# A change to a kernel

A Trainium2 kernel in raw Bass. Each change is traced through the code before it is run; then its result is given, and at the end why.

## The inputs

From the reference program:

~~~python
D_MODEL = 2048
BATCH = 1
SEQ = 256
DEPTH = 1
POOL_WIDTH = 1024
POOL_GROUPS = 4
POOL_WINDOWS = (2, 4, 8, 16)
POOL_GROUP_DIM = POOL_WIDTH // POOL_GROUPS
CONF_WIDTH = 1024
CONF_KERNEL = 31
SCONV_WIDTH = 1024
SCONV_KERNEL = 3
N_BRANCH = 3
OFF_POOL = POOL_WIDTH
OFF_CONF = OFF_POOL + 2 * CONF_WIDTH
OFF_SCONV = OFF_CONF + 3 * SCONV_WIDTH
D_IN = OFF_SCONV + N_BRANCH * D_MODEL
D_FF = 5504
FFN_KERNEL = 3
EPS = 1e-6
DEPTH_2 = 2
GRID_W = 64
CTX_LEN = 256
HD = 64
H_A = 8
D_A = H_A * HD
H_B = 12
HKV_B = 4
D_B = H_B * HD
KV_B = HKV_B * HD
H_C = 6
NOPE_C = 128
ROPE_DIM = 64
QK_C = NOPE_C + ROPE_DIM
V_C = 128
D_C = H_C * V_C
Q_LORA = 768
KV_LORA = 512
D_MIX = D_A + D_B + D_C
N_IN = 3 * D_A + D_B + 2 * KV_B + Q_LORA + KV_LORA + ROPE_DIM + D_MIX
NA_ROWS = 8
NA_COLS = 16
SW_WINDOW = 128
SW_BLOCK = 128
Q_BLOCK = 128
ROPE_BASE = 10000.0
ADA_SCALE = 0.5
NEG_INF = -1e30
_drawn_inputs = setup_inputs
def setup_inputs(seed=0):
    out = dict(first_inputs(seed))
    for name, value in second_inputs(seed + 1).items():
        if name != "x":
            out[name + "_2"] = value
    return out
def setup_inputs(seed=0):
    import zlib
    import numpy as np
    out = dict(_drawn_inputs(seed))
    spreads = {}
    factors = {'gate_b': 8.0,
     'pool_scale': 2.673,
     'conf_conv_b': 4.894,
     'conf_ln_g': 3.374,
     'conf_ln_b': 8.0,
     'ctx_2': 3.242,
     'norm_w_2': 8.0,
     'b_ada_2': 8.0,
     'qn_a_2': 8.0,
     'kn_a_2': 8.0,
     'rpb_a_2': 8.0,
     'qn_b_2': 8.0,
     'kn_b_2': 8.0,
     'sink_b_2': 8.0,
     'qa_norm_2': 8.0,
     'kva_norm_2': 8.0,
     'w_qb_2': 4.386,
     'qn_c_2': 8.0,
     'kn_c_2': 8.0}
    for name, (base, spread) in spreads.items():
        noise = np.random.default_rng([zlib.crc32(name.encode()), seed]).standard_normal(out[name].shape)
        drawn = base * np.exp(spread * noise) if base else spread * noise
        out[name] = __import__('jax').numpy.asarray(drawn.astype(out[name].dtype))
    for name, factor in factors.items():
        out[name] = (out[name] * factor).astype(out[name].dtype)
    return out
~~~

## The kernel

This version passes the check below. Parts that the changes do not touch are left out, as marked.

~~~python
from contextlib import ExitStack
import numpy as np
import concourse.bass as bass
from concourse import mybir
F32 = mybir.dt.float32
F32R = mybir.dt.float32r
ALU = mybir.AluOpType
ACT = mybir.ActivationFunctionType
AX_X = mybir.AxisListType.X
P = 128
D = 2048
S = 256
KD = D // P
EPS = 1e-6
SLOTS = 8
HI_SLOTS = 4
QW = 8 * P
# ... lines 18 to 21 left out
LATE = 3
# ... lines 23 to 32 left out
FF_CH = D_FF // P
FF_GROUP = 8
FF_GROUPS = FF_CH // FF_GROUP
FF_REST = FF_CH - FF_GROUPS * FF_GROUP
FF_K = 3
LAYERS = 2
# ... lines 39 to 43 left out
SW_WINDOW = 128
GRID_W = 64
NA_ROWS, NA_COLS = 8, 16
NEG = -1e30
# ... lines 48 to 55 stand in the diff
    out = [dict(pre=[], mods=[], rows=[], fold=[], add=[]) for _ in range(n)]
    for t, (nq, m) in list(enumerate(zip(quarters, mods), 0)):
        if t == 0 and before:
            for _ in range(before):
                out[0]["pre"].append((pos, a))
                if a % 8 == 7:
                    for lag, what in zip(lags, ("rows", "fold", "add")):
                        out[min(lag, n - 1)][what].append(a // 8)
                pos, a = pos + 1, a + 1
        out[t].update(pos=pos, cpos=cpos, nq=nq)
        pos += nq
        cpos += nq
        for _ in range(m):
            out[t]["mods"].append((pos, a))
            if a % 8 == 7:
# ... lines 71 to 77 stand in the diff
Z_SPLIT = [(2, 6, 8), (4, 5, 7)]
Z_BEFORE = 0
# ... lines 80 to 104 stand in the diff
for _name, _nq, _nt in PHASES:
    Q0[_name], T0[_name] = _q, _t
    _q, _t = _q + _nq, _t + _nt
NQ = _q
def _banks():
    banks, free, last = [], [], {}
    for name, _, nt in PHASES:
        for t in range(nt):
            ts = len(banks)
            b = ts % 2 if name[:2] in ("za", "zb") else (ts + 2 * (name == "out0")) % BANKS
            if name == "mix" and t >= BANKS:
                b += BANKS
            banks.append(b)
# ... lines 118 to 122 left out
for _l in range(LAYERS):
    CHUNKS.update({Q0[f"kvb{_l}"] + _i: KV_LORA // P for _i in range(12)})
    CHUNKS.update({Q0[f"qb{_l}"] + _i: Q_LORA // P for _i in range(9)})
CHUNKS.update({Q0["ffn_rest"] + 4 * FF_REST + _i: FF_REST for _i in range(16)})
def _converted():
    of = []
    for name, nq, _ in PHASES:
        own = set()
        if name == "ffn":
            own = {FFN_AT[g] + pos for g in range(FF_GROUPS) for e in FFN_WEAVE[g] for pos, _ in e["mods"]}
# ... lines 133 to 140 stand in the diff
NC = len(SQ)
C0 = {name: next(c for c, s in enumerate(SQ) if s >= Q0[name]) for name, _, _ in PHASES}
FFN_C = 3 * KD
def used(s, d):
    return P * CHUNKS.get(s, 8) if isinstance(d, int) and d == 0 else QW
PARAMS = [("norm1_g", KD), ("norm2_g", KD), ("gate_b", 3 * KD), ("pool_scale", KB),
          ("conf_w", KB * CONF_K), ("conf_b", KB), ("ln_g", KB), ("ln_b", KB), ("sconv_w", KB * SCONV_K),
          ("ffn_w", FF_CH * 2 * FF_K), ("final_g", KD), ("norm_w", LAYERS * KD), ("b_ada", LAYERS * 3 * KD), ("cvec", KD * 2),
          ("qn_a", LAYERS), ("kn_a", LAYERS), ("qn_b", LAYERS), ("kn_b", LAYERS),
          ("qa_norm", LAYERS * 6), ("kva_norm", LAYERS * 4), ("qn_cn", LAYERS), ("qn_cr", LAYERS),
          ("kn_cn", LAYERS), ("kn_cr", LAYERS), ("sink", LAYERS * H_B)]
PO = {}
_o = 0
for _name, _n in PARAMS:
# ... lines 155 to 160 left out
for _name, _n in CONSTS:
# ... lines 162 to 165 left out
for _l in range(LAYERS):
# ... lines 167 to 183 left out
def build(nc, stream, xT, ctxT, params, consts, natten, out):
# ... lines 185 to 189 left out
    def region(name, size):
        at[name] = top[0]
        top[0] += (size + 31) // 32 * 32
        assert top[0] <= nc.sbuf_usable_end, (name, top[0], nc.sbuf_usable_end)
    def sb(name, shape, dt, where, off=0):
        return nc.alloc_sbuf_tensor_at(name, [P] + list(shape), dt, offset=at[where] + off)
    region("raw", SLOTS * QW * 4)
    region("whi", HI_SLOTS * QW * 4)
    region("x", KD * 2 * S * 4)
    region("hcat", KD * 4 * S * 4)
    region("q", 38 * KIB)
# ... lines 201 to 207 stand in the diff
    region("halves_r", P * 4)
    raw = sb("raw", [SLOTS, QW], F32, "raw")
    wlo = sb("wlo", [SLOTS, QW], F32R, "raw")
    whi = sb("whi", [HI_SLOTS, QW], F32R, "whi")
    X = sb("X", [KD, 2 * S], F32, "x")
    hcat = sb("hcat", [KD, 4 * S], F32R, "hcat")
# ... lines 214 to 216 left out
    qkv = sb("qkv", [12, 2 * S], F32, "q")
# ... lines 218 to 242 left out
    hfull = sb("hfull", [2, 2, S], F32, "q", 28 * KIB)
    crow = sb("crow", [2 * QW], F32, "q", 0)
    row_product = sb("row_product", [2, QW], F32, "q", 8 * KIB)
# ... lines 246 to 252 stand in the diff
    sq = sb("sq", [4, 2 * S], F32, "work", 0)
    sq_hi = sb("sq_hi", [4, 2 * S], F32R, "work", 0)
    halves_r = sb("halves_r", [P], F32R, "halves_r")
# ... lines 256 to 275 left out
    with ExitStack() as ctx:
        psum = ctx.enter_context(nc.psum_tensor("psum", [P, 8, 512], F32))
        def sem(name):
            return ctx.enter_context(nc.semaphore(name))
        raw_in = [sem(f"raw_in{i}") for i in range(SLOTS)]
# ... lines 281 to 331 left out
        gate0_mods = sem("gate0_mods")
# ... lines 333 to 379 left out
        def job(name, srcs, n, width, scale=(), cat=(), after=None, roped=False, eps=EPS, at_=None, pairs=None):
# ... lines 381 to 394 left out
        JOBS_OF = {}
# ... lines 396 to 461 left out
        def projections(name, l):
            w = chunks_w(l)
            tiles_, items = [], {}
            def at_(u, *item):
                items.setdefault(u, []).append(item)
            def heads_at(js, tile0):
                for n, j in enumerate(js):
                    t = tile0 + n
                    lag = 3 if l and name == "a" else 2
                    at_(t + lag, "sum", j, 0, 1)
# ... lines 472 to 476 left out
            if name in "ab":
                nt = 12 if name == "a" else 10
                nq_, nv_ = (4, 4) if name == "a" else (6, 2)
                for t in range(nt):
                    tiles_.append((Q0[f"{name}{l}"] + 2 * t, 2, 8, hcat, 0, w if t < nq_ else 2 * S, qkv, t))
                heads_at(JOBS_OF[f"{name}{l}"], 0)
                for n, v in enumerate(VTS_OF[f"{name}{l}"]):
# ... lines 484 to 490 stand in the diff
                    tiles_.append((Q0[f"qb{l}"] + t, 1, 6, hcat, 10, w, cqk, QROPE + t // 3 if t % 3 == 0 else 2 * (t // 3) + t % 3 - 1))
                k0, v0, q0_ = 11, 17, 23
                ckv, cq = JOBS_OF[f"ckv{l}"][0], JOBS_OF[f"cq{l}"][0]
                at_(4, "sq", ckv, 0, 4, 3)
                at_(5, "sum", ckv, 0, 4)
                at_(5, "fin", ckv)
                for m in range(5):
                    at_(6 + m, "cat", ckv, m)
                at_(9, "sq", cq, 0, 3, 7)
                at_(10, "sum", cq, 0, 3)
                at_(k0, "sq", cq, 3, 6, 10)
                at_(k0 + 1, "sum", cq, 3, 6)
                at_(k0 + 1, "fin", cq)
# ... lines 504 to 556 left out
        def pair_of(l, kind, c, qt):
            q0 = P * qt
            ctx_q = qt >= 2
            k0, nk = (S, S) if ctx_q else (0, 2 * S)
# ... lines 561 to 611 left out
        def _(sp):
            def x_piece(i):
                n = KD // X_PIECES
                sp.dma_start(X[:, n * i:n * i + n, 0:S], xT[:, n * i:n * i + n, :]).then_inc(x_in[i], 16)
            def first(n):
                sp.wait_ge(weights_used, n + 1)
                sp.dma_start(raw[:, n, :], stream[n]).then_inc(raw_in[n], 16)
# ... lines 619 to 634 left out
            def load(n0, i):
                for k in range(SLOTS):
# ... lines 637 to 640 left out
                    sp.dma_start(raw[:, k, :], src).then_inc(raw_in[k], 16)
            n = SLOTS
            while n < NQ:
# ... lines 644 to 650 left out
                else:
                    sp.wait_ge(weights_used, n + 1)
                    w = used(n, 0)
                    sp.dma_start(raw[:, n % SLOTS, 0:w], stream[n][:, 0:w]).then_inc(raw_in[n % SLOTS], 16)
                    n += 1
            done = [(0, 4), (4, 8), (8, 12), (12, 15), (15, 16)]
            for a, b in done:
                sp.wait_ge(x_tile, XT["out1"] + b)
                sp.dma_start(out[:, a:b, :], X[:, a:b, 0:S]).then_inc(out_done, 16)
            sp.wait_ge(out_done, 16 * len(done))
        @block.scalar
        def _(act):
            def hi(c, d=0):
# ... lines 664 to 666 left out
                slot = s % SLOTS
                act.wait_ge(raw_in[slot], 16 * (s // SLOTS + 1) + 16 // SLOTS * d)
                act.wait_ge(weights_used, (SQ[c - HI_SLOTS] + SLOTS if c >= HI_SLOTS else HI_SLOTS + c) + d + 1)
                n = used(s, d)
                act.activation(whi[:, c % HI_SLOTS, 0:n], raw[:, slot, 0:n], ACT.Copy).then_inc(hi_ready, 1)
# ... lines 672 to 676 left out
            def squares(j, a, b):
                J = jobs[j]
                if J["name"] in SPLIT:
# ... lines 680 to 683 left out
                    act.activation(sq_hi[:, i + 1, 0:J["width"]], sq[:, i, 0:J["width"]], ACT.Copy).then_inc(sq_split, 1)
                    return
                for m in range(a, b):
                    ap, _, p0, p1 = J["srcs"][m]
# ... lines 688 to 691 left out
                    act.activation(sq[p0:p1, n % 4, 0:J["width"]], ap, ACT.Square).then_inc(sq_ready, 1)
# ... lines 693 to 696 left out
            def cat_hi_part(J, m):
                _, parts, cat, k = J["cat"][m]
# ... lines 699 to 706 left out
            def run_job(j):
                J = jobs[j]
# ... lines 709 to 714 left out
            def piece(n, nb, cat, k, c0):
                act.wait_ge(piece_ready, n + nb + 1)
                act.activation(pick(cat, k, c0, c0 + S), tmp[:, n % 2, 0:S], ACT.Copy).then_inc(piece_hi, 1)
            def of_tile(func, dst, bank, s, d, no, nb, bias=0.0, width=S, scale=1.0, c0=0, done=sig_ready):
                act.wait_ge(weights_used, s + d + SLOTS + 1)
                act.wait_ge(sig_used, no + nb + 1)
# ... lines 721 to 774 left out
            for k in range(16):
                hi(C0["pool"] + k + AHEAD)
                if k % 2 == 1:
                    t = k // 2
                    act.wait_ge(weights_used, Q0["pool"] + k + SLOTS + 1)
# ... lines 780 to 799 left out
            for k in range(2):
                hi(C0["mix"] + k + AHEAD)
                act.wait_ge(weights_used, Q0["mix"] + k + SLOTS + 1)
# ... lines 803 to 850 left out
            def y_hi(l, g):
# ... lines 852 to 856 left out
                act.activation(hcat[:, at:at + b - a, 0:chunks_w(l)], X[:, a:b, 0:chunks_w(l)], ACT.Copy).then_inc(ycat_hi, 1)
# ... lines 858 to 873 left out
            def ffn(weave_, c0, cb, n, g=0, at_=None, wide=None):
                for t, e in enumerate(weave_):
                    if wide is not None and 0 < t <= 2 * n:
                        ts = T0["ffn"] + 32 * wide + t - 1
                        act.wait_ge(weights_used, SQ[c0 + weave_[t - 1]["cpos"] + 1] + SLOTS + 1)
                        act.wait_ge(psum_free, BANKS + ts - 1)
                        act.activation(tmp[:, (t - 1) % 2, S:2 * S], psum[:, BANK[ts], S:2 * S], ACT.Copy).then_inc(up_right, 1)
# ... lines 881 to 928 left out
            def projected(name, l):
                tiles_, items = projections(name, l)
# ... lines 931 to 939 left out
            def for_heads(todo, first, l):
                for it in sorted(todo, key=lambda it: it[0] not in ("sq", "csq")):
                    if it[0] == "fin":
                        root(it[1])
                    elif it[0] == "csq":
                        n, C = it[1], csqs[it[1]]
                        if n == CSQS * l:
                            ckv = jobs[JOBS_OF[f"ckv{l}"][0]]
                            act.wait_ge(cat_lo, ckv["cat0"] + len(ckv["cat"]))
                        if C["psum"]:
                            act.wait_ge(weights_used, tiles_of_c[l][C["tile"]][0] + SLOTS + 1)
# ... lines 951 to 954 left out
                        act.activation(csq[:, n % 4, 0:C["width"]], C["src"], ACT.Square).then_inc(csq_ready, 1)
# ... lines 956 to 991 left out
            def gate(l, z):
                name, t = Z_TILE[l][z]
                of_tile(ACT.Tanh, tmp, BANK[T0[name] + t], SQ[C0[name] + 2 * t + 1], 0, SIG[f"z{l}"] + z, 0,
                        width=chunks_w(l), scale=0.5)
# ... lines 996 to 1013 left out
            for l in range(LAYERS):
# ... lines 1015 to 1020 left out
                for m in range(KD // 2):
                    pair(JOBS_OF[f"hx{l}"][0], m)
                    if l and m == 0:
                        act.wait_ge(x_tile, XT["out0"] + KD + 1)
                        act.wait_ge(rsq_used, RS["out0"] + KD + 1)
# ... lines 1026 to 1054 left out
                for t, e in enumerate(OUT_WEAVE):
                    for k in range(2 if t < KD - 1 else 1):
                        hi(C0["out0"] + 2 * t + k + AHEAD)
                    act.wait_ge(x_tile, XT["out0"] + t + 1)
                    act.wait_ge(rsq_used, RS["out0"] + t + 1)
# ... lines 1060 to 1064 left out
        def _(vec):
            def fence():
                vec.drain()
            def stage(name):
                vec.drain().then_inc(vector_stage, 1)
            def lo(c, d=0, dc=None):
# ... lines 1071 to 1073 left out
                slot = s % SLOTS
# ... lines 1075 to 1078 left out
            def tile_done(s, d):
                vec.wait_ge(weights_used, s + d + SLOTS + 1)
            def axpy(dst, src, scalar):
                return vec.scalar_tensor_tensor(dst, src, scalar, dst, ALU.mult, ALU.add)
            def cat_lo_part(J, m):
                ap, parts, cat, k = J["cat"][m]
# ... lines 1085 to 1093 left out
            def deviation(j):
                J = jobs[j]
# ... lines 1096 to 1110 left out
            def cat_chunk(j, m):
                J = jobs[j]
                if m < len(J["cat"]):
                    ap, parts, cat, k = J["cat"][m]
# ... lines 1115 to 1128 left out
            def pair(j, m, between=None):
                _, c = jobs[j]["pairs"]
# ... lines 1131 to 1361 left out
            def mean_squares(l, g):
                n, bank = 6 * l + g, col_bank(g)
                nb = 4 if g < 3 else chunks_w(l) // P
# ... lines 1365 to 1370 left out
                if g < 3:
                    own, other = psum[:, bank, 0:8], kpe_sum.unsqueeze(1).to_broadcast([P, 2, 4])
                else:
                    own, other = psum[:, bank, 32:40], psum[:, bank, 40:48].rearrange("p (h b) -> p h b", h=2)[:, :, 0:nb]
# ... lines 1375 to 1377 left out
                own = own.rearrange("p (h b) -> p h b", h=2)[:, :, 0:nb]
                vec.tensor_tensor(st, own, other, ALU.add).then_inc(col_used, 1)
# ... lines 1380 to 1456 left out
            def ffn(weave_, c0, q0, t0, cb, block0, n, g=0, at_=None, wide=None):
                for t, e in enumerate(weave_):
# ... lines 1459 to 1492 left out
                    elif n < FF_GROUP or wide == FF_GROUPS - 2:
# ... lines 1494 to 1501 left out
                if t == 0:
                    deviation(JOBS_OF["norm2"][0])
                    vec.drain().then_inc(norm2_rst, 1)
# ... lines 1505 to 1510 stand in the diff
                if m >= 0 and m % 2 == 1:
                    pair(JOBS_OF["hc0"][0], m // 2)
            def last_extra(t):
                if t == 0:
                    pair(JOBS_OF["hc0"][0], KD // 2)
            ffn(REST_WEAVE, C0["ffn_rest"], Q0["ffn_rest"], T0["ffn_rest"], 0, 0, FF_REST, at_=rest_extra)
            for g in range(FF_GROUPS):
                ffn(FFN_WEAVE[g], C0["ffn"] + FFN_C * g, Q0["ffn"] + FFN_AT[g], T0["ffn"] + 32 * g,
# ... lines 1519 to 1535 stand in the diff
                w, i = jobs[j]["width"], 2 * (split_no(j) % 2)
                vec.wait_ge(sq_split, split_no(j) + 1)
                vec.tensor_tensor(sq_hi[:, i, 0:w], sq[:, i, 0:w], sq_hi[:, i + 1, 0:w].bitcast(F32),
                                  ALU.subtract).then_inc(sq_ready, 1)
            def projected(name, l):
                tiles_, items = projections(name, l)
# ... lines 1542 to 1549 stand in the diff
                    if nq == 2:
                        lo(SQ.index(s) + 1 + AHEAD)
                    w, dst, j = tiles_[u][5:8]
                    for it in items[u]:
                        if it[0] == "sqlo" and not low_by_pool(it[1]):
                            square_low(it[1])
                    tile_done(s + nq - 1, 0)
# ... lines 1557 to 1652 left out
            def z_beside(kind, l, carry):
# ... lines 1654 to 1658 left out
                for s in range(4 * n):
# ... lines 1660 to 1669 left out
                    if s < len(carry):
                        for_heads(carry[s], l, over=True)
                    if s == 1:
# ... lines 1673 to 1678 stand in the diff
            def gate_col(c, j):
                return ada_t[:, c, j:j + 1] if isinstance(j, int) else ada_t[:, c, bass.ds(j, 1)]
            for l in range(LAYERS):
# ... lines 1682 to 1685 left out
                def last_context():
                    tile_done(Q0["out0"] + OUT_WEAVE[-1]["pos"] + 1, 0)
                    xj = X[:, KD - 1, S:2 * S]
                    vec.scalar_tensor_tensor(xj, psum[:, 5, 0:S], ada_t[:, 1, 3 * KD - 1:3 * KD], xj, ALU.mult, ALU.add)
                    vec.drain().then_inc(x_tile, 1)
                    stage("out0")
# ... lines 1692 to 1750 left out
                def row_products(e):
                    for pos, a in e["mods"]:
# ... lines 1753 to 1756 left out
                        vec.wait_ge(raw_in[s % SLOTS], 16 * (s // SLOTS + 1))
# ... lines 1758 to 1771 left out
                else:
                    gains(1)
                    vec.wait_ge(crow_in, 16)
                    for t, e in enumerate(OUT_WEAVE):
                        row_products(e)
                        if t:
                            lo(C0["out0"] + 2 * t + AHEAD - 1)
                        lo(C0["out0"] + 2 * t + AHEAD)
                        s = Q0["out0"] + e["pos"] + 1
                        out_tile(0, t, BANK[T0["out0"] + t], s, 0)
                        vec.drain().then_inc(x_tile, 1)
        @block.tensor
# ... lines 1784 to 1790 stand in the diff
                    pe.wait_ge(lo_ready, s + q + d + 1)
                    if ready:
                        ready(q)
                    for k in range(nch):
                        kk = (k0 + 8 * q + k) % KD
                        h, l_ = weight(s + q, P * k)
# ... lines 1797 to 1803 stand in the diff
                            last.then_inc(weights_used, 1 + (len(rows) if q == nq - 1 else 0))
                        if beside_ and k % 4 == 3:
                            beside_(2 * q + k // 4)
            def wide_tile(s, d, ts, td, c0, k0=0, ready=None):
                pe.wait_ge(psum_free, FREE[ts] + td)
                for q in range(2):
                    pe.wait_ge(lo_ready, s + q + d + 1)
                    if ready:
                        ready(q)
                    for k in range(8):
                        last = wide_chunk(s + q, BANK[ts], c0, k, (k0 + 8 * q + k) % KD, q == 0 and k == 0, q == 1 and k == 7)
                    last.then_inc(weights_used, 1)
            def wide_chunk(s, bank, c0, k, kk, first, last):
# ... lines 1817 to 1833 left out
            def mod_quarters(mods, q0, d):
                for m, (pos, a) in enumerate(mods):
                    s, q = q0 + pos, a % 8
                    if m % 2 == 0:
                        for s_ in (q0 + pos_ for pos_, _ in mods[m:m + 2]):
                            pe.wait_ge(raw_in[s_ % SLOTS], 16 * (s_ // SLOTS + 1) + 16 // SLOTS * d)
# ... lines 1840 to 1851 left out
            def first_two(name, ready):
                s, t, width = C0[name], T0[name], S
# ... lines 1854 to 1887 left out
            def sums(j, a, b):
                J = jobs[j]
# ... lines 1890 to 1901 left out
                for m in range(a, b):
                    _, sel, p0, p1 = J["srcs"][m]
# ... lines 1904 to 1910 left out
            def cat_ready(j):
                J = jobs[j]
                pe.wait_ge(cat_lo, J["cat0"] + len(J["cat"]))
            pe.sem_inc(weights_used, SLOTS)
# ... lines 1915 to 1927 left out
            tile(C0["conf"] + 2, 0, T0["conf"] + 1, 0, hcat, S, 2 * S, S,
                 beside_=lambda n: sums(JOBS_OF["norm1"][0], 4 * n, 4 * n + 4))
# ... lines 1930 to 1950 left out
            def branch(name, cat, c0, loff, k0):
                def body(i):
                    for t in range(8):
                        s, ts = C0[name] + 24 * i + 3 * t, T0[name] + 16 * i + 2 * t
# ... lines 1955 to 1972 left out
            wide_tile(C0["wo"], 0, T0["wo"], 0, S, ready=lambda q: pe.wait_ge(piece_lo, PIECE["acc"] + 8 * q + 8 + 2))
# ... lines 1974 to 1978 left out
            def down_tile(s, d, ts, td, nch):
                pe.wait_ge(psum_free, FREE[ts] + td)
# ... lines 1981 to 1984 left out
            def late(q0, d, t0, td, nch, ready, halved):
                for first in (True, False):
                    if not first:
                        ready()
                    for t in range(LATE):
                        if first:
                            pe.wait_ge(psum_free, t0 + t + td + 1)
# ... lines 1992 to 2004 left out
            def ffn(weave_, c0, q0, t0, cb, block0, n, g=0, at_=None, first=None, wide=False, group=None):
                def ready(k):
                    pe.wait_ge(piece_lo, FF_GROUP * g + (PIECE["ffn"] + cb + k + 2))
                dc, td = FFN_C * g, 32 * g
# ... lines 2009 to 2030 left out
            for g_ in range(FF_GROUPS):
                if g_ == 1:
                    pe.wait_ge(h2_lo, KD)
                ffn(FFN_WEAVE[g_], C0["ffn"] + FFN_C * g_, Q0["ffn"] + FFN_AT[g_], T0["ffn"] + 32 * g_,
                    FF_REST + FF_GROUP * g_, FFN_BLOCK[g_], FF_GROUP,
                    at_=JOBS_OF["hc0"][0] if g_ == FF_GROUPS - 2 else None, wide=0 < g_ < FF_GROUPS - 1, group=g_)
            def projected(name, l):
                tiles_, items = projections(name, l)
                first = T0[f"{name}{l}"]
                for u, (s, nq, nch, cat, k0, w) in enumerate(t[0:6] for t in tiles_):
                    if u == 1 and PAIRS_OF[f"{name}{l}"][0]:
                        pe.wait_ge(o_used, PAIRS_OF[f"{name}{l}"][0])
                    for_heads(items[u], first, l)
                    ready = None
                    if name == "a" and l and u == 4:
                        ready = lambda q: pe.wait_ge(h_lo, jobs[JOBS_OF["hc1"][0]]["pair0"] + 4 * q + 4 + 2)
                    if name == "c" and u == 11:
# ... lines 2048 to 2056 stand in the diff
                    if it[0] == "sum":
                        sums(it[1], it[2], it[3])
                    elif it[0] == "col":
                        n, C = it[1], csqs[it[1]]
# ... lines 2061 to 2066 left out
                        for b in range(C["width"] // P):
# ... lines 2068 to 2140 left out
            def z_beside(kind, l, carry):
                name, us = f"z{kind}{l}", PAIRS_OF[f"{kind}{l}"]
                at = beside(kind, l)
                def slot(s):
                    if s < len(carry):
                        for_heads(carry[s], T0[f"{kind}{l}"], l)
                    if s == 2:
                        pe.wait_ge(vt_used, VTS_OF[f"{kind}{l}"][-1] + 1)
                        pe.wait_ge(vector_stage, STAGE[f"{kind}{l}"])
# ... lines 2150 to 2157 stand in the diff
                pe.wait_ge(sq_ready, J["src0"] + 1)
                pe.wait_ge(rsq_ready, RS["out0"] + KD)
                for b in range(2):
                    pe.matmul(psum[:, 6, b:b + 1], racc[:, 0, P * b:P * b + P], ones[:, 0:1], start=True, stop=False)
# ... lines 2162 to 2170 left out
            def last_out0(c, quarters=(0, 1), between=None):
                s, bank = C0["out0"] + OUT_WEAVE[-1]["cpos"], 5 if c else BANK[T0["out0"] + KD - 1]
                if not c:
                    pe.wait_ge(psum_free, FREE[T0["out0"] + KD - 1])
# ... lines 2175 to 2188 left out
            def out_chunks(l, t, a, b, rows=()):
                s, ts, w = C0[f"out{l}"] + 2 * t, T0[f"out{l}"] + t, chunks_w(l)
                dst = psum[:, BANK[ts], 0:w]
                if a == 0:
                    pe.wait_ge(psum_free, FREE[ts])
                for kk in range(a, b):
                    if kk in (a, 8):
                        pe.wait_ge(lo_ready, s + kk // 8 + 1)
                    if kk in [first for first, _ in YCAT]:
                        pe.wait_ge(ycat_lo, len(YCAT) * l + sum(first <= kk for first, _ in YCAT))
                    if rows and kk == KD - 1:
                        pe.wait_ge(gate_mods, rows[-1][1] + 1)
# ... lines 2201 to 2210 left out
                    if kk % 8 == 7:
                        last.then_inc(weights_used, 1 + (len(rows) if kk == KD - 1 else 0))
            for l in range(LAYERS):
# ... lines 2214 to 2262 left out
                for t, e in enumerate(OUT_WEAVE):
                    if t < 2:
                        out_chunks(l, t, Y_EARLY, KD, rows=e["mods"])
                    elif t < KD - 1:
                        tile(C0["out0"] + e["cpos"], 0, T0["out0"] + t, 0, hcat, 0, 2 * S, w, k0=Y_PLACE,
                             rows=e["mods"], rows_made=gate_mods)
# ... lines 2269 to 2271 left out
        def _(pool):
            def piece(n, nb, cat, k, c0, loff):
                pool.wait_ge(piece_hi, n + nb + 1)
                pool.tensor_tensor(pick(cat, k, c0 + loff, c0 + loff + S), tmp[:, n % 2, 0:S],
                                   pick(cat, k, c0, c0 + S).bitcast(F32), ALU.subtract).then_inc(piece_lo, 1)
# ... lines 2277 to 2327 left out
            pool.dma_start(X[:, :, S:2 * S], ctxT).then_inc(ctx_in, 16)
# ... lines 2329 to 2355 left out
            pool.wait_ge(weights_used, Q0["wo"] + 31 + SLOTS + 1)
# ... lines 2357 to 2385 left out
            for l in range(LAYERS):
                r = resid.rearrange("p (k t) -> p k t", k=KD)[:, :, 0:S]
                pool.wait_ge(vector_stage, STAGE["out0" if l else "x_ffn"])
                pool.dma_start(r, X[:, :, 0:S]).then_inc(spilled, 16)
# ... lines 2390 to 2393 left out
                    square_low(j)
                pool.wait_ge(vt_used, VTS_OF[f"a{l}"][1] + 1)
                biases_in(f"a{l}")
# ... lines 2397 to 2403 stand in the diff
                for a, b, done in ((0, 8, 4), (8, KD, len(YCAT))):
                    pool.wait_ge(ycat_lo, len(YCAT) * l + done)
                    pool.dma_start(X[:, a:b, 0:S], r[:, a:b, :]).then_inc(resid_in[a // 8], 16)
                    if l == 0:
                        pool.dma_start(X[:, a:b, S:2 * S], ctxT[:, a:b, :]).then_inc(resid_in[a // 8], 16)
                if l == 0:
                    pool.memset(racc[:, 0, :], 0.0)
                    pool.drain()
                    for k in range(KD - 1):
                        add_square(RS["out0"] + k, k % 2, 0, racc[:, 0, :])
                    pool.drain().then_inc(sq_ready, 1)
                    add_square(RS["out0"] + KD, KD % 2, 0, racc[:, 0, S:2 * S])
# ... lines 2416 to 2422 left out
def _stream(w):
    w_in = _quarters(w["w_in"][0])
    parts = []
    def put(a):
        parts.append(a.reshape(-1, P, QW))
    put(w_in[[KB + c + 8 * g for c in range(8) for g in range(2)]])
    put(w_in[0:8])
    put(w_in[[24 + c + o for c in range(8) for o in (8, 16, 0)]])
    put(w["pool_w"][0].reshape(2, 2, 2, P, 2, P).transpose(0, 3, 1, 4, 2, 5))
    for proj, g in (("sconv_proj", 2), ("pool_proj", 0), ("conf_proj", 1)):
        put(np.concatenate([w_in[48 + 16 * g:64 + 16 * g], _quarters(w[proj][0])], axis=1))
    put(_quarters(w["w_o"][0]))
# ... lines 2435 to 2448 stand in the diff
        weave_ = FFN_WEAVE[g] if g >= 0 else REST_WEAVE
        tiles_ = [up[c + FF_CH * v] for c in range(a, b) for v in range(2)] + list(_quarters(w["ffn_down"][0][P * a:P * b]))
        put_woven(weave_, tiles_, ada[8 * FFN_BLOCK[max(g, 0)]:])
    for l in range(LAYERS):
        u = w["w_in_2"][l]
        qa, ka, va, qb, kb, vb, cq, ckv, kpe, z = np.split(
            u, [512, 1024, 1536, 2304, 2560, 2816, 3584, 4096, 4160], axis=1)
        zq = _quarters(np.concatenate([z[:, :512], _heads(z[:, 512:1280], 1), z[:, 1280:]], axis=1))
# ... lines 2457 to 2470 stand in the diff
        put(_quarters(np.concatenate([part for t in range(0, H_C, 2) for part in (
            q[:, t:t + 2, NOPE:].reshape(Q_LORA, -1), q[:, t, :NOPE], q[:, t + 1, :NOPE])], axis=1)))
        o = w["w_out_2"][l]
        oq = _quarters(np.concatenate([o[:512], _heads(o[512:1280], 0), o[1280:]], axis=0))
        if l:
            put(oq)
        else:
            put_woven(OUT_WEAVE, oq, rows_out)
    return np.concatenate(parts)
def _heads(a, axis):
    a = np.moveaxis(a, axis, 0)
    a = a.reshape(H_B, HD, -1)[B_ORDER].reshape(H_B * HD, -1)
# ... lines 2483 to 2559 left out
~~~

## The check

Each version is built for the chip and then run in the instruction-level simulator with its race detector on. The run must end, and the outputs must be finite and agree with the reference within bounds. A version can fail by a data race, a semaphore race, a deadlock, NaN or inf, wrong values, a read of memory that it has not written, or a refusal by the build. The simulator fills memory that was never written with NaN and refuses most reads of bytes that still belong to an earlier tile.

## Change 1, to the kernel above

~~~diff
--- before.py
+++ after.py
@@ -48,8 +48,7 @@
 B_ORDER = [3 * (2 * t + a) + i for t in range(2) for i in range(3) for a in range(2)]
 ADA_BLOCKS = LAYERS * 3 * D // 512
 MOD_FFN = [0, 2, 2, 0, 2, 2, 2, 0, 2, 2, 0, 2, 2, 2, 0, 2] + [0] * LATE + [2, 0] * 5 + [0] * 3
-MOD_FEW = [0, 2, 0, 0, 2, 0, 0, 2, 0, 0, 2, 0, 0, 2, 0, 0] + [0] * LATE + [2, 0, 0, 2, 0, 0, 2] + [0] * 6
-MOD_GROUPS = [MOD_FEW if g == 0 else MOD_FFN for g in range(FF_GROUPS)]
+MOD_GROUPS = [[0] * len(MOD_FFN) if g == 0 else MOD_FFN for g in range(FF_GROUPS)]
 assert all(len(m) == 2 * FF_GROUP + KD for m in MOD_GROUPS)
 def weave(quarters, mods, before=0, lags=(0, 1, 2)):
     out, pos, cpos, a, n = [], 0, 0, 0, len(quarters)
@@ -71,7 +70,7 @@
                 for lag, what in zip(lags, ("rows", "fold", "add")):
                     out[min(t + 1 + lag, n - 1)][what].append(a // 8)
             pos, a = pos + 1, a + 1
-    assert a % 8 == 0
+    assert a % 4 == 0
     return out
 FFN_WEAVE = [weave([2] * 2 * FF_GROUP + [1] * KD, m, lags=(0, 3, 4)) for m in MOD_GROUPS]
 REST_WEAVE = weave([2] * 2 * FF_REST + [1] * KD, [0] * (2 * FF_REST + KD))
@@ -80,25 +79,35 @@
 Z_FRONT = [[], [4, 5, 6]]
 Z_CONV = [[[4], [5, 6]], [[], [], [7, 8], [9, 10]]]
 Z_PAIRS = 4
-MOD_C = [1, 1, 2, 1, 2, 1, 2, 1, 2, 1, 2]
-C_WEAVE = weave([2] * 11, MOD_C)
-C_CHUNKS = sum(MOD_C) // 2
+ROW_MODS = dict(za0=[1, 1, 2, 1, 2, 1], zb0=[1] * 8, c0=[1, 1, 2, 1, 2, 1, 2, 1, 2, 1, 2])
+ROW_WEAVE = {name: weave([2] * len(m), m) for name, m in ROW_MODS.items()}
+ROWS0, _n = {}, 0
+for _name, _m in ROW_MODS.items():
+    ROWS0[_name] = _n
+    _n += sum(_m)
+ROW_CHUNKS = _n // 2
 MOD_OUT = [0] + [2, 2, 3, 2, 2, 3, 2, 2, 3, 2, 2, 3, 2, 2] + [0]
 Z_WEAVE = [weave([2] * Z_SPLIT[0][0], [0] * KD), weave([2] * Z_SPLIT[1][0], [0] * KD, Z_BEFORE)]
 OUT_WEAVE = weave([2] * KD, MOD_OUT)
 Z_MODS = [0, Z_BEFORE]
 FFN_BLOCK = [sum(map(sum, MOD_GROUPS[:g])) // 8 for g in range(FF_GROUPS)]
 FFN_AT = [3 * KD * g + 8 * FFN_BLOCK[g] for g in range(FF_GROUPS)]
-C_BLOCK = 3 * D // 512 - sum(MOD_C) // 8
-BLOCKS = [*range(C_BLOCK), *range(3 * D // 512, 5 * D // 512)]
+_blocks = range(5 * D // 512)
+ROW_BLOCKS = [*range(2 * D // 512, 3 * D // 512)] + [5 * D // 512 - 2, 5 * D // 512 - 1]
+ROW_BLOCKS = ROW_BLOCKS[4 - min(ROW_CHUNKS // 4, 4):ROW_CHUNKS // 4 if ROW_CHUNKS > 16 else 4]
+ROW_OF = [4 * b + i for b in ROW_BLOCKS for i in range(4)]
+BLOCKS = [b for b in _blocks if b not in ROW_BLOCKS]
+assert len(ROW_OF) == ROW_CHUNKS
 assert 8 * len(BLOCKS) == sum(map(sum, MOD_GROUPS)) and sum(MOD_OUT) == 2 * KD and not Z_BEFORE
+def row_mods(name):
+    return sum(ROW_MODS.get(name, ()))
 PHASES = [("conf", 32, 16), ("pool", 16, 8), ("sconv", 48, 24), ("mix", 2, 8),
           ("br_c", 48, 32), ("br_a", 48, 32), ("br_b", 48, 32), ("wo", 32, 16),
           ("ffn_rest", 4 * FF_REST + 16, 2 * FF_REST + 16), ("ffn", 3 * KD * FF_GROUPS + 8 * len(BLOCKS), 32 * FF_GROUPS)]
 for _l in range(LAYERS):
     _n = Z_SPLIT[_l]
-    PHASES += [(f"z{_l}", 2 * _n[0] + Z_MODS[_l], _n[0]), (f"a{_l}", 24, 12), (f"za{_l}", 2 * _n[1], _n[1]),
-               (f"b{_l}", 20, 10), (f"zb{_l}", 2 * _n[2], _n[2]), (f"c{_l}", 22 + (0 if _l else sum(MOD_C)), 11), (f"kvb{_l}", 12, 12),
+    PHASES += [(f"z{_l}", 2 * _n[0] + Z_MODS[_l], _n[0]), (f"a{_l}", 24, 12), (f"za{_l}", 2 * _n[1] + row_mods(f"za{_l}"), _n[1]),
+               (f"b{_l}", 20, 10), (f"zb{_l}", 2 * _n[2] + row_mods(f"zb{_l}"), _n[2]), (f"c{_l}", 22 + row_mods(f"c{_l}"), 11), (f"kvb{_l}", 12, 12),
                (f"qb{_l}", 9, 9), (f"out{_l}", 32 + (0 if _l else sum(MOD_OUT)), 16)]
 Q0, T0 = {}, {}
 _q = _t = 0
@@ -133,8 +142,8 @@
         elif name in ("z0", "z1"):
             l = int(name[1])
             own = {pos for e in Z_WEAVE[l] for pos, _ in e["pre"] + e["mods"]}
-        elif name in ("c0", "out0"):
-            own = {pos for e in (C_WEAVE if name == "c0" else OUT_WEAVE) for pos, _ in e["mods"]}
+        elif name in ROW_WEAVE or name == "out0":
+            own = {pos for e in ROW_WEAVE.get(name, OUT_WEAVE) for pos, _ in e["mods"]}
         of += [Q0[name] + k for k in range(nq) if k not in own]
     return of
 SQ = _converted()
@@ -201,7 +210,7 @@
     region("consts", CO["invcount"] * 4)
     region("small", (96 * 2 + KD * 3 + 24 + LAYERS * H_B + S + 120) * 4)
     region("work", 16 * KIB)
-    region("gate_mod", 3 * KD * 4)
+    region("gate_mod", 4 * KD * 4)
     region("cs", KD * 32 * 4)
     region("crow", 2 * QW * 4 - KD * 32 * 4 - PO["final_g"] * 4 // 32 * 32)
     region("params", NPARAM * 4)
@@ -246,7 +255,7 @@
     crow0 = sb("crow0", [2, QW], F32, "cs", 0)
     c_silu = sb("c_silu", [2, KD], F32, "gate_mod", 0)
     gate_half = sb("gate_half", [KD], F32, "gate_mod", 2 * KD * 4)
-    gate0_half = sb("gate0_half", [2, C_CHUNKS], F32, "gate_mod", 2 * KD * 4)
+    gate0_half = sb("gate0_half", [2, ROW_CHUNKS], F32, "gate_mod", 2 * KD * 4)
     ln_sum = sb("ln_sum", [2, S], F32, "q", 20 * KIB)
     up = sb("up", [S], F32, "work", 6 * KIB)
     o = 0
@@ -484,7 +493,7 @@
                     at_(nt - nv_ + n + 2, "vt", v, nt - nv_ + n)
             else:
                 for t in range(11):
-                    tiles_.append((Q0[f"c{l}"] + (2 * t if l else C_WEAVE[t]["pos"]), 2, 8, hcat, 0, 2 * S if t < 5 else w, qkv, t + 6 if t < 5 else t - 5))
+                    tiles_.append((Q0[f"c{l}"] + (2 * t if l else ROW_WEAVE["c0"][t]["pos"]), 2, 8, hcat, 0, 2 * S if t < 5 else w, qkv, t + 6 if t < 5 else t - 5))
                 for t in range(12):
                     tiles_.append((Q0[f"kvb{l}"] + t, 1, 4, ckvcat, 0, 2 * S, cqk if t < 6 else qkv, KN + t if t < 6 else t - 6))
                 for t in range(9):
@@ -1505,6 +1514,7 @@
             def ctx_extra(t):
                 m = t - 2 * FF_GROUP
                 if t == 0:
+                    fence()
                     gains(0)
                 if t == 1:
                     deviation(JOBS_OF["hc0"][0])
@@ -1519,17 +1529,17 @@
                     FF_REST + FF_GROUP * g, FFN_BLOCK[g], FF_GROUP, at_={FF_GROUPS - 2: ctx_extra, FF_GROUPS - 1: last_extra}.get(g),
                     wide=g if 0 < g < FF_GROUPS - 1 else None)
             stage("x_ffn")
-            def gate0_products(e):
-                for pos, a in e["mods"]:
-                    s, (half_, t) = Q0["c0"] + pos, divmod(a, C_CHUNKS)
-                    j = 4 * C_BLOCK + t
+            def gate0_products(name, e, out, some=slice(None)):
+                for pos, a in e["mods"][some]:
+                    s, (half_, t) = Q0[name] + pos, divmod(ROWS0[name] + a, ROW_CHUNKS)
+                    j = ROW_OF[t]
                     vec.wait_ge(crow0_in, 16 * (half_ + 1))
                     vec.wait_ge(raw_in[s % SLOTS], 16 * (s // SLOTS + 1))
                     for c in range(2):
                         start = gate0_half[:, c, t:t + 1] if half_ else pv("b_ada", j)
                         total = ada_t[:, c, j:j + 1] if half_ else gate0_half[:, c, t:t + 1]
                         fence()
-                        last = vec.tensor_tensor_reduce(psum[:, 6:8, :].rearrange("p b c -> p (b c)"), raw[:, s % SLOTS, :],
+                        last = vec.tensor_tensor_reduce(out.rearrange("p b c -> p (b c)"), raw[:, s % SLOTS, :],
                                                         crow0[:, c, :], 1.0, start, ALU.mult, ALU.add, total)
                     last.then_inc(gate0_mods, 1)
             def square_low(j):
@@ -1542,8 +1552,8 @@
                 for u, (s, nq) in enumerate(t[0:2] for t in tiles_):
                     if name == "a" and l and Z_PAIRS + u <= KD // 2:
                         pair(JOBS_OF["hc1"][0], Z_PAIRS + u)
-                    if name == "c" and l == 0 and u < len(C_WEAVE):
-                        gate0_products(C_WEAVE[u])
+                    if name == "c" and l == 0 and u < len(ROW_WEAVE["c0"]):
+                        gate0_products("c0", ROW_WEAVE["c0"][u], psum[:, 6:8, :])
                     if u < len(tiles_) - 1 or name != "c":
                         lo(SQ.index(s) + AHEAD)
                     for_heads(items[u], l)
@@ -1673,6 +1683,8 @@
                         stage(f"{kind}{l}")
                     if p is not None and p >= 2:
                         gated(us[p - 2])
+                    if name in ROW_WEAVE and s % 4 in (1, 2):
+                        gate0_products(name, ROW_WEAVE[name][s // 4], X[:, KD - 2:KD, :], slice(s % 4 - 1, s % 4))
                     if p is not None and p < len(us):
                         norms(us[p])
                 z_done(l, z0 + n - 1)
@@ -1784,7 +1796,7 @@
         def _(pe):
             def weight(c, col, n=P):
                 return whi[:, c % HI_SLOTS, col:col + n], wlo[:, SQ[c] % SLOTS, col:col + n]
-            def tile(s, d, ts, td, cat, c0, loff, width, nq=2, nch=8, k0=0, ready=None, beside_=None, rows=(), rows_made=None):
+            def tile(s, d, ts, td, cat, c0, loff, width, nq=2, nch=8, k0=0, ready=None, beside_=None, rows=(), rows_made=None, made=0):
                 pe.wait_ge(psum_free, FREE[ts] + td)
                 dst = psum[:, BANK[ts], 0:width]
                 for q in range(nq):
@@ -1797,7 +1809,7 @@
                         pe.matmul(dst, h, cat[:, kk, c0:c0 + width], start=(q == 0 and k == 0), stop=False)
                         pe.matmul(dst, h, cat[:, kk, c0 + loff:c0 + loff + width], start=False, stop=False)
                         if rows and q == nq - 1 and k == nch - 1:
-                            pe.wait_ge(rows_made, rows[-1][1] + 1)
+                            pe.wait_ge(rows_made, made + rows[-1][1] + 1)
                         last = pe.matmul(dst, l_, cat[:, kk, c0:c0 + width], start=False,
                                          stop=(q == nq - 1 and k == nch - 1))
                         if k == nch - 1:
@@ -2048,9 +2060,9 @@
                         cat_ready(JOBS_OF[f"ckv{l}"][0])
                     if name == "c" and u == 23:
                         cat_ready(JOBS_OF[f"cq{l}"][0])
-                    rows = C_WEAVE[u]["mods"] if name == "c" and l == 0 and u < len(C_WEAVE) else ()
+                    rows = ROW_WEAVE["c0"][u]["mods"] if name == "c" and l == 0 and u < len(ROW_WEAVE["c0"]) else ()
                     tile(SQ.index(s), 0, first + u, 0, cat, 0, 2 * S, w, nq=nq, nch=nch, k0=k0, ready=ready,
-                         rows=rows, rows_made=gate0_mods)
+                         rows=rows, rows_made=gate0_mods, made=ROWS0["c0"])
                 return items[len(tiles_):]
             def for_heads(todo, first, l):
                 for it in todo:
@@ -2150,8 +2162,9 @@
                     if s in at:
                         attend(at[s], us)
                 for t in range(Z_SPLIT[l]["ab".index(kind) + 1]):
+                    rows = ROW_WEAVE[name][t]["mods"] if name in ROW_WEAVE else ()
                     tile(C0[name] + 2 * t, 0, T0[name] + t, 0, hcat, 0, 2 * S, chunks_w(l),
-                         beside_=lambda h: slot(4 * t + h))
+                         beside_=lambda h: slot(4 * t + h), rows=rows, rows_made=gate0_mods, made=ROWS0.get(name, 0))
             def token_sums(j):
                 J = jobs[j]
                 pe.wait_ge(stat_ready, j)
@@ -2397,7 +2410,7 @@
                 for j in JOBS_OF["b1"] if l else ():
                     square_low(j)
                 if l == 0:
-                    pool.wait_ge(gate0_mods, C_CHUNKS)
+                    pool.wait_ge(gate0_mods, ROW_CHUNKS)
                     crow0_load(1)
                     pool.wait_ge(vt_used, VTS_OF["c0"][-1] + 1)
                     pool.dma_start(crow[:, :], c_dram[0].unsqueeze(0).to_broadcast([P, P * KD])).then_inc(crow_in, 16)
@@ -2435,14 +2448,19 @@
     up = _quarters(w["ffn_up"][0])
     ada = w["w_ada_2"].reshape(LAYERS, 8, 2, P, 12, 512).transpose(0, 4, 1, 3, 2, 5).reshape(-1, P, QW)
     ada = ada.reshape(-1, 8, P, QW)[BLOCKS].reshape(-1, P, QW)
-    rows = w["w_ada_2"][:, :, 2 * D:].reshape(LAYERS, KD, P, KD, P).transpose(0, 3, 4, 2, 1).reshape(LAYERS, KD, P, 2, QW)
-    rows_c = rows[0, KD - C_CHUNKS:].transpose(2, 0, 1, 3).reshape(-1, P, QW)
-    rows_out = rows[1].transpose(0, 2, 1, 3).reshape(-1, P, QW)
+    rows = w["w_ada_2"].reshape(LAYERS, KD, P, 3 * KD, P).transpose(0, 3, 4, 2, 1).reshape(-1, P, 2, QW)
+    rows_c = rows[ROW_OF].transpose(2, 0, 1, 3).reshape(-1, P, QW)
+    rows_out = rows[-KD:].transpose(0, 2, 1, 3).reshape(-1, P, QW)
     def put_woven(weave_, tiles_, mods):
         for e, t in zip(weave_, tiles_):
             put(t)
             for _, a_ in e["mods"]:
                 put(mods[a_])
+    def put_rows(name, tiles_):
+        if name in ROW_WEAVE:
+            put_woven(ROW_WEAVE[name], tiles_, rows_c[ROWS0[name]:])
+        else:
+            put(tiles_)
     for g in range(-1, FF_GROUPS):
         b = FF_REST + FF_GROUP * (g + 1)
         a = 0 if g < 0 else FF_REST + FF_GROUP * g
@@ -2457,14 +2475,11 @@
         na, nb = Z_SPLIT[l][0], sum(Z_SPLIT[l][:2])
         put_woven(Z_WEAVE[l], zq[:na], ())
         put(_quarters(np.concatenate([qa, ka, va], axis=1)))
-        put(zq[na:nb])
+        put_rows(f"za{l}", zq[na:nb])
         put(_quarters(np.concatenate([_heads(qb, 1), kb, vb], axis=1)))
-        put(zq[nb:])
+        put_rows(f"zb{l}", zq[nb:])
         cw = _quarters(np.concatenate([ckv, kpe, kpe, cq], axis=1))
-        if l:
-            put(cw)
-        else:
-            put_woven(C_WEAVE, cw, rows_c)
+        put_rows(f"c{l}", cw)
         kv = w["w_kvb_2"][l].reshape(KV_LORA, H_C, 2, P)
         put(_quarters(kv.transpose(0, 2, 1, 3).reshape(KV_LORA, -1)))
         q = w["w_qb_2"][l].reshape(Q_LORA, H_C, QK_C)
~~~

### Trace

1. The hunks in order.
   - Constants: group 0 of the FFN loses all its modulation quarters. The `weave` assert becomes `a % 4`.
   - `ROW_MODS`, `ROW_WEAVE` and `ROWS0` spread gate rows over `za0`, `zb0` and `c0`. `ROW_OF` and `BLOCKS` are recomputed, and the phase lengths of `za0` and `zb0` grow.
   - `_converted` leaves out the row quarters of all three phases.
   - `gate_mod` grows to `4 * KD * 4`, and `gate0_half` becomes `[2, ROW_CHUNKS]`.
   - `projections` uses the new weave name.
   - A `fence()` comes before `gains(0)`.
   - `gate0_products` takes a phase, an output scratch and a slice. `z_beside` calls it with `X[:, KD - 2:KD, :]`.
   - PE `tile` gains `made`, and the z tiles gain `rows`.
   - Pool waits `gate0_mods` at `ROW_CHUNKS`.
   - `_stream` packs the new order.

2. Counts. `za0` has 1+1+2+1+2+1 = 8 rows over 6 tiles, `zb0` has 8 over 8 tiles, and `c0` has 16 over 11 tiles. `Z_SPLIT[0] = (2, 6, 8)` matches the first two. The total is 32, so `ROW_CHUNKS` = 16, and each weave meets `a % 4 == 0`. `ROW_BLOCKS` starts as [8, 9, 10, 11, 18, 19], sliced [0:4] to 8..11. `ROW_OF` is therefore 32..47, length 16, as asserted. `BLOCKS` is 0..7 and 12..19, 16 blocks. `MOD_FFN` holds 22 + 10 = 32, and four groups give 128 = 8 * 16. The assert closes.

3. FFN addressing. `FFN_BLOCK` = [0, 0, 4, 8, 12] and `FFN_AT` = 48g + 8 * block = 0, 48, 128, 208, 288. Group 0 has 48 quarters and each later group has 80, so the phase is 48 + 320 = 368, equal to 240 + 128. The stream slices `ada[8 * FFN_BLOCK[...]:]` likewise. It closes.

4. Are the values that `gains(0)` reads ready? It runs at group 3, t = 0. Blocks 0..3 come from group 1 and 4..7 from group 2, so all eight non-gate blocks of layer 0 have been scheduled. The last quarters of group 2 stand at t = 27. Their add is at min(27 + 1 + 4, 31) = 31, directly before `gains(0)`. The Trainium skill says that a read after a write on VectorE is not safe through the per-op drain alone. The added `fence()` is an explicit `vec.drain()` ahead of the read. It closes for a Vector add; the add's own line is left out.

5. Row data. `rows` becomes 96 column chunks of [P, 2, QW], still ordered by (row partition, k). `rows[ROW_OF]` transposed by (2, 0, 1, 3) gives index half * 16 + t. The vector code computes `divmod(ROWS0[name] + a, ROW_CHUNKS)`. In `za0`, a = 0 gives (0, 0), j = 32; in `zb0`, a = 7 gives 15, so (0, 15), j = 47; in `c0`, a = 0 gives (1, 0) and a = 15 gives (1, 15). These match `put_rows`. `rows[-KD:]` is chunks 80..95, the layer 1 gate as before.

6. Bytes of `gate_mod`. `c_silu` takes 128 bytes at 0 and `gate0_half` takes 2 * 16 * 4 = 128 at 128, ending at 256 = 4 * 16 * 4. Growth is 64 bytes. First halves write `gate0_half` in `za0` and `zb0`; second halves read it in `c0`, behind a `fence()` each time. `gate_half` aliases it only for the later `out0` rows.

7. Does the half switch deadlock? Products 0..15 need `crow0_in` at 16, and products 16..31 need 32. Pool reloads after `gate0_mods >= 16`, reached at the end of `zb0`, so every reader of the first half is complete. `c0` then waits for 32. The call `crow0_load(0)` is left out; the block following `biases_in(f"a{l}")` up to `crow0_load(1)` is printed and contains none, so the first load is earlier on Pool, ahead of the new wait. No cycle is visible.

8. PE against Vector in the z phases. The tile waits `made + rows[-1][1] + 1` before its last matmul: `za0` tile 0 waits 1, tile 2 waits 4, tile 5 waits 8; `zb0` tile 7 waits 16; `c0` tile 0 waits 17. Vector makes the rows at s = 4t + 1 and 4t + 2 with slices [0:1] and [1:2]; no entry holds more than two. PE calls `slot(4t + 2)` at q = 1, k = 3, before the wait at k = 7. So the attention work for s up to 4t + 2 has already been issued when PE stops. Only `slot(4t + 3)` follows, and Vector reaches that later. No cycle appears.

9. Slots. Each tile has two quarters and at most two rows, and neighbouring tiles have at most three rows together, as `c0` had. The row quarter at p + 3 needs quarter p - 5 released. The last chunk increments `weights_used` by `1 + len(rows)`, so all slots return. ACT `gate` reads `SQ[C0[name] + 2 * t + 1]`, which follows the woven position.

10. The riskiest write: could `X[:, 14:16, :]` still be wanted? Its shape is [P, 2, 512] fp32, which merges to 1024 elements and matches both inputs; SBUF is legal for VectorE. X columns 0:S were copied by Pool's `pool.dma_start(r, X[:, :, 0:S]).then_inc(spilled, 16)` and are reloaded only after `ycat_lo`; the context columns reload from `ctxT`. The `y_hi` line reads X as the attention output. By widths 512, 768, 768, kinds a and b would fill chunks 0..9 and c chunks 10..15, so the attention output would reach 14 and 15 only after these phases. The scratch value is likely never read.

11. Does the spill read finish before the first scratch write at s = 1 of `za0`? The gated outputs already need that ordering for other X chunks, but the Vector wait on `spilled`, and its place relative to s = 1, is left out. The product does wait `crow0_in`, issued by Pool; whether that load follows a spill wait is also left out. This remains a possible race, not a shown one.

12. Successive scratch writes are all on Vector with a drain before each, so they do not collide. Leaving banks 6 and 7 alone in the z phases avoids the attention's PSUM traffic; `c0` keeps its former banks.

13. Weighing: counts, layout, slots and semaphore thresholds agree. The riskiest new access is the X scratch, covered by the spill and later reload, with its exact wait unprinted. The forecast is a pass, with a data race on X as the main alternative.

Verdict before the run: it passes the check (chance of passing: 66 in 100).

### Result

The version passed the check. It also gave the right result on a Trainium2 chip.

## Why change 1 passed

A near version failed with a data race:

~~~text
RaceCondition: Single-core race (core 0)
READ(ada_t_65) without proper synchronization with prior op WRITE(ada_t_65) which is DVE instruction #1359, but this READ is only synchronized with DVE instructions through #1358.
Prior Instruction I-9387 : DVE TensorTensor out=[dt.float32@ada_t_65_set+28:[[192, 128], [1, 4]]] in=[dt.float32@row_sum_74_set:[[8, 128], [1, 4]], dt.float32@par_62_set+718:[[878, 128], [1, 4]]] op=AluOpType.add 
[cut]
~~~

From that version to this one:

~~~diff
--- before.py
+++ after.py
@@ -1515,4 +1515,5 @@
                 m = t - 2 * FF_GROUP
                 if t == 0:
+                    fence()
                     gains(0)
                 if t == 1:
~~~

The place most easily broken is the first read by `gains(0)`. In the starting kernel group 0 made blocks 0 and 1 through `MOD_FEW`, so group 2 ended on block 9, a gate block. Block 7 was its second block, finished well before `gains(0)`.

With group 0 empty, `FFN_BLOCK` is 0, 0, 4, 8, 12, and group 2 ends on block 7. Its last quarters stand at t = 27, so the add is clipped by `min(t + 1 + lag, n - 1)` to t = 31. Group 3 calls `gains(0)` at t = 0.

The near version lacks only `fence()` there. Its message names a DVE `TensorTensor` add writing four elements at `ada_t_65_set+28`, which are columns 28 to 31, block 7. The reader is synchronized "only ... through #1358" while the write is #1359. The reader's instruction is cut; `gains(0)` is likely, as adding the fence before it cures the run.

The rule comes from the Trainium skill's VectorE page and the message: program order on VectorE does not protect a read after a write. `fence()` is `vec.drain()`, an explicit drain that waits for the engine to go idle. Whether the near version reads stale data on a chip: not run.

The trace in hindsight. Step 4 decided it: it placed block 7's add at t = 31, directly before `gains(0)`, and named the added `fence()` as the closing line. The left-out line of the add, which step 4 flagged, is shown by the message to be a DVE add.

Step 7 rested on the unprinted `crow0_load(0)`, steps 10 and 11 on unprinted waits and `YCAT`, and step 6's remark on `gate_half` on unprinted readers. The pass settles step 11's doubt for the simulator's race detector. The chip run gave the right result but does not by itself prove that ordering.

To carry over. When a change moves producers to other loop groups, recompute which producer now comes last before each consumer on VectorE, and check that a drain, or a wait that covers that producer's completion, stands between them, since queue order does not make that read safe.
